# A change to a kernel

A Trainium2 kernel in Tile for eight cores. Each change is traced through the code before it is run; then its result is given, and at the end why.

## The inputs

From the reference program:

~~~python
D_MODEL = 2048
BATCH = 1
SEQ = 128
DEPTH = 1
DEC_BATCH = 1
DEC_SEQ = 512
PAST_LEN = 128
GRID_W = 64
N_MOD = 6
EPS = 1e-6
DN_HEADS = 8
DN_DK = 128
DN_DV = 128
DN_CHUNK = 64
CONV_K = 3
QK_W = DN_HEADS * DN_DK
V_W = DN_HEADS * DN_DV
GM_GROUPS = 8
GM_CH = 128
GM_WIDTH = GM_GROUPS * GM_CH
GM_CHUNK = 128
N_IN = 2 * QK_W + 2 * V_W + 4 * DN_HEADS + 2 * GM_WIDTH + 2 * D_MODEL
PEER_HEADS = 8
PEER_NKEYS = 128
PEER_EXPERTS = PEER_NKEYS * PEER_NKEYS
PEER_DKEY = 256
PEER_TOPK = 16
PEER_TOKEN_BLOCK = 128
kernel_name = "hybrid_deltanet_gmlp_peer_diffusion_step"
_drawn_inputs = setup_float32
def setup_float32(seed: int = 0) -> dict:
    key = jax.random.key(0)
    ks = jax.random.split(key, 32)
    f32 = jnp.float32
    L, D = DEPTH, D_MODEL
    nrm = lambda k, shape, scale: jax.random.normal(k, shape, f32) * scale
    dt = jnp.exp(jax.random.uniform(ks[11], (L, 2, DN_HEADS), f32, np.log(1e-3), np.log(1e-1)))
    return {
        'x_prompt': nrm(ks[0], (BATCH, SEQ, D), 1.0),
        'x_sample': nrm(ks[1], (DEC_BATCH, DEC_SEQ, D), 1.0),
        'state_delta': nrm(ks[2], (DEC_BATCH, DEPTH, 2, DN_HEADS, DN_DK, DN_DV), DN_DK ** -0.5),
        'c': nrm(ks[3], (DEC_BATCH, D), 1.0),
        'c_ctx': nrm(ks[4], (D,), 1.0),
        'w_mod': nrm(ks[5], (L, D, N_MOD * D), D ** -0.5),
        'b_mod': nrm(ks[6], (L, N_MOD * D), 0.02),
        'norm_mix': 1.0 + nrm(ks[7], (L, D), 0.02),
        'w_in': nrm(ks[8], (L, D, N_IN), D ** -0.5),
        'conv_w': nrm(ks[9], (L, CONV_K, 2 * QK_W + V_W), CONV_K ** -0.5),
        'dn_a_log': jnp.log(jax.random.uniform(ks[10], (L, 2, DN_HEADS), f32, 1.0, 16.0)),
        'dn_dt_bias': dt + jnp.log(-jnp.expm1(-dt)),
        'dn_norm': 1.0 + nrm(ks[12], (L, DN_DV), 0.02),
        'gm_norm': 1.0 + nrm(ks[13], (L, GM_WIDTH), 0.02),
        'gm_w_s': nrm(ks[14], (L, GM_GROUPS, GM_CHUNK, GM_CHUNK), GM_CHUNK ** -0.5),
        'gm_b_s': 1.0 + nrm(ks[15], (L, GM_GROUPS, GM_CHUNK), 0.02),
        'w_branch_a': nrm(ks[16], (L, V_W, D), V_W ** -0.5),
        'w_branch_b': nrm(ks[17], (L, GM_WIDTH, D), GM_WIDTH ** -0.5),
        'w_out': nrm(ks[18], (L, D, D), D ** -0.5),
        'norm_ffn': 1.0 + nrm(ks[19], (L, D), 0.02),
        'peer_w_query': nrm(ks[20], (L, D, PEER_HEADS, PEER_DKEY), D ** -0.5),
        'peer_sub_keys': nrm(ks[21], (L, PEER_HEADS, 2, PEER_NKEYS, PEER_DKEY // 2), (PEER_DKEY // 2) ** -0.5),
        'peer_u': nrm(ks[22], (L, PEER_EXPERTS, D), D ** -0.5),
        'peer_v': nrm(ks[23], (L, PEER_EXPERTS, D), PEER_HEADS ** -0.5),
        'norm_final': 1.0 + nrm(ks[24], (D,), 0.02),
    }
def setup_float32(seed=0):
    import zlib
    import numpy as np
    out = dict(_drawn_inputs(seed))
    spreads = {}
    factors = {'dn_norm': 22.505,
     'gm_norm': 20.016,
     'gm_b_s': 22.832,
     'norm_ffn': 10.89,
     'norm_final': 8.146}
    for name, (base, spread) in spreads.items():
        noise = np.random.default_rng([zlib.crc32(name.encode()), seed]).standard_normal(out[name].shape)
        drawn = base * np.exp(spread * noise) if base else spread * noise
        out[name] = __import__('jax').numpy.asarray(drawn.astype(out[name].dtype))
    for name, factor in factors.items():
        out[name] = (out[name] * factor).astype(out[name].dtype)
    return out
def setup_inputs():
    return {k: jnp.asarray(v).astype(jnp.bfloat16) for k, v in setup_float32(0).items()}
~~~

## The kernel

This version passes the check below. Parts that the changes do not touch are left out, as marked.

~~~python
import numpy as np
import ml_dtypes
import concourse.bass as bass
import concourse.tile as tile
from concourse import mybir
from concourse.kernels.custom_comms.mesh import tile_mesh_einops_device
DEBUG = False
F32 = mybir.dt.float32
BF = mybir.dt.bfloat16
U32 = mybir.dt.uint32
ACT = mybir.ActivationFunctionType
ALU = mybir.AluOpType
# ... lines 13 to 16 left out
def input_shard_spec():
    return {
        "x_prompt": (None, None, C8),
        "x_sample": (None, None, C8),
        "state_delta": (None, None, None, C8, None, None),
        "norm_mix": (None, C8),
        "norm_ffn": (None, C8),
        "norm_final": (C8,),
        "gm_norm": (None, C8),
        "gm_w_s": (None, C8, None, None),
        "gm_b_s": (None, C8, None),
        "dn_a_log": (None, None, C8),
        "dn_dt_bias": (None, None, C8),
        "w_branch_a": (None, None, C8),
        "w_branch_b": (None, None, C8),
        "w_out": (None, None, C8),
        "peer_w_query": (None, None, C8, None),
        "peer_sub_keys": (None, C8, None, None, None),
        "peer_u": (None, C8, None),
        "peer_v": (None, C8, None),
    }
def _pos_table():
    rows = 8
    r, col = np.meshgrid(np.arange(rows, dtype=np.float32), np.arange(64, dtype=np.float32), indexing="ij")
    freq = (1.0 / (np.float32(10000.0) ** (np.arange(512, dtype=np.float32) / np.float32(512)))).astype(np.float32)
    def enc(p):
        ang = p.reshape(-1, 1) * freq
        return np.concatenate([np.sin(ang), np.cos(ang)], axis=-1)
    return np.concatenate([enc(r), enc(col)], axis=-1).astype(np.float32)
def kernel(tc, ins, outs):
    nc = tc.nc
# ... lines 48 to 53 stand in the diff
            return
        d = nc.dram_tensor("dbg_" + name, list(shape), dt)
        if not isinstance(ap, (list, tuple)):
            nc.sync.dma_start(out=d[tuple(slice(None) for _ in shape)], in_=ap)
            return
        for h, (a, b) in enumerate(((0, 384), (384, 640))):
            nc.sync.dma_start(out=d[tuple(slice(None) for _ in shape[:-1]) + (slice(a, b),)], in_=ap[h])
    j = np.arange(128)
    ident = np.eye(128, dtype=np.float32)
    tu = (j[:, None] <= j[None, :]).astype(np.float32)
    tl = (j[:, None] >= j[None, :]).astype(np.float32)
    constf = np.concatenate([ident, tu, tl, np.ones((128, 128), np.float32)], axis=1)
    lv = []
    for lvl in range(7):
        b = 1 << lvl
        mf = ((j[None, :] // b) % 2 == 1) & (j[:, None] // b == j[None, :] // b - 1)
        lv.append(mf)
    masks = [m for m in lv] + [m.T for m in lv] + [tu, tl, -30000.0 * (1 - tu), -30000.0 * (1 - tl)]
    iota = np.broadcast_to(j[None, :].astype(np.float32), (128, 128))
# ... lines 73 to 76 left out
    cb_d = nc.inline_tensor(np.ascontiguousarray(constb), name="cb")
    pos_d = nc.inline_tensor(_pos_table(), name="posemb")
    hsel_d = nc.inline_tensor(np.ascontiguousarray(np.broadcast_to(np.eye(8, dtype=np.float32)[:, None, :], (8, 128, 8))), name="hsel")
    import contextlib
    es = contextlib.ExitStack()
    with es:
# ... lines 83 to 87 left out
        def iv():
            return ps.tile([128, 1024], F32, name="iv", tag="iv", bufs=2)
# ... lines 90 to 93 left out
        def sm(dt=F32):
            return ps.tile([128, 512 if dt == F32 else 1024], dt, name="sm", tag="sm", bufs=2)
# ... lines 96 to 99 left out
                tc, out, in_, repeat=repeat, rearrange=rearrange, sizes=sizes, replica_groups=GROUPS, stream=stream
            )
        d_ = nc.sync.dma_start
        cf = con.tile([128, 4, 128], F32, name="cf_s")
        cb = con.tile([128, 4, 128], BF, name="cb_s")
        hsel = con.tile([128, 8], F32, name="hsel_s")
        epsc = con.tile([128, 2], F32, name="epsc")
        mhalf = con.tile([128, 8], F32, name="mhalf")
        V.memset(mhalf[:], -0.5)
        V.memset(epsc[:, 0:1], EPS)
        identF, tuF, tlF, onesF = (cf[:, i, :] for i in range(4))
        identB, onesB, b128, iotaB = (cb[:, i, :] for i in range(4))
        p1s = contextlib.ExitStack()
        p1 = p1s.enter_context(tc.sbuf_pool(name="p1", bufs=1))
        p0s = contextlib.ExitStack()
        p0 = p0s.enter_context(tc.sbuf_pool(name="p0", bufs=1))
        def f640():
# ... lines 117 to 123 stand in the diff
        posb = p0.tile([128, 4, 256], F32, name="posb")
        xb = p0.tile([128, 5, 256], BF, name="xb")
        d_(out=posb[:], in_=pos_d[:, bass.ds(pid * 256, 256)].rearrange("(c p) d -> p c d", p=128))
        d_(out=xb[:, 1:5, :], in_=I["x_sample"][0].rearrange("(c p) d -> p c d", p=128))
        d_(out=xb[:, 0, :], in_=I["x_prompt"][0])
        crow = p0.tile([32, 128], BF, name="crow")
# ... lines 130 to 140 stand in the diff
            t = w8("wmod")
            d_(out=t[:], in_=wm[:, bass.ds(pid * 256 + i * 2048, 256)].rearrange("(k p) n -> p k n", p=128))
            return t
        wmods = {}
        wmods[1] = load_wmod(1)
        wmods[0] = load_wmod(0)
        wi = I["w_in"][0]
        def load_w(name, off, n, t=None):
            if t is None:
# ... lines 150 to 155 stand in the diff
        S.activation(junk[:], xb[:, 0, :], ACT.Square, accum_out=ss1[:, 0:1])
        for g in range(2):
            V.tensor_tensor(
                out=x0[:, 1 + 2 * g : 3 + 2 * g, :], in0=xb[:, 1 + 2 * g : 3 + 2 * g, :], in1=posb[:, 2 * g : 2 * g + 2, :], op=ALU.add
            )
            for c in (1 + 2 * g, 2 + 2 * g):
                S.activation(junk[:], x0[:, c, :], ACT.Square, accum_out=ss1[:, c : c + 1])
# ... lines 163 to 183 stand in the diff
            pst = fl()
            for m in range(2):
                for k in range(16):
                    T.matmul(
                        pst[:, m * 4 : m * 4 + 4],
                        lhsT=t[:, k, m * 128 : (m + 1) * 128],
                        rhs=cmat[:, k, :],
                        start=(k == 0),
                        stop=(k == 15),
# ... lines 193 to 199 stand in the diff
        x0T = [per.tile([128, 2, n], F32, name="x0T" + "AB"[h]) for h, n in enumerate((384, 256))]
        for m in range(2):
            pt = iv()
            for c in range(5):
                T.transpose(pt[:, c * 128 : (c + 1) * 128], x0[:, c, m * 128 : (m + 1) * 128], identF)
            for h, (a, b) in enumerate(HF):
                V.tensor_copy(x0T[h][:, m, :], pt[:, a:b])
        def rstd_cols(pool, ssg, n, nm, sqrt=False):
            sst = pool.tile([128, n], F32, name="sst" + nm)
            V.tensor_reduce(out=sst[:], in_=ssg[:].rearrange("p r c -> p c r"), axis=AX.X, op=ALU.add)
            S.activation(sst[:], sst[:], ACT.Sqrt, bias=epsc[:, 0:1], scale=1.0 / 2048)
            V.reciprocal(sst[:], sst[:])
            return sst
        def split(pool, col, n, nm):
            t = pool.tile([128, 2, n], BF, name="sp" + nm)
            V.tensor_copy(t[:, 0, :], col)
            V.tensor_tensor(out=t[:, 1, :], in0=col, in1=t[:, 0, :], op=ALU.subtract)
            return t
        def bcast_rows(dst, col, cs, rhs, extra=None):
            for n, c in enumerate(cs):
                o = dst[:, n * 128 : (n + 1) * 128]
                for q in range(2):
                    T.matmul(
                        o, lhsT=col[:, q, c : c + 1].broadcast_to([128, 128]), rhs=rhs,
                        start=(q == 0), stop=(q == 1 and extra is None),
                    )
                if extra is not None:
                    T.matmul(o, lhsT=identB, rhs=extra, start=False, stop=True)
        for i in (1, 0):
            do_mod(i)
# ... lines 230 to 236 stand in the diff
        hall = gab(per, lambda n: [128, 8, 2, n], "hall")
        def modulate(dst, x, rstd, cs, h, A, ish, pool, last=None):
            n = HF[h][1] - HF[h][0]
            rr = fl()
            bcast_rows(rr, rstd, cs, identB)
            for m in (1, 0):
                xn = last[m] if last is not None else pool.tile([128, 384], F32, name="xn", tag="xn", bufs=2)
                V.tensor_tensor(out=xn[:, 0:n], in0=x[h][:, m, :], in1=rr[:, 0:n], op=ALU.mult)
                for a, b, k in seg[h]:
                    if m == 0:
                        V.tensor_scalar(
                            out=dst[:, m, a:b], in0=xn[:, a:b], scalar1=A[:, m, k : k + 1], scalar2=modc[:, ish, m, k : k + 1],
                            op0=ALU.mult, op1=ALU.add,
                        )
                    else:
                        S.activation(
                            dst[:, m, a:b], xn[:, a:b], ACT.Identity, scale=A[:, m, k : k + 1], bias=modc[:, ish, m, k : k + 1]
                        )
# ... lines 255 to 298 stand in the diff
        wmods[2] = load_wmod(2)
        wmods[3] = load_wmod(3)
        def proj(W, c0, src, evac, nk=16):
            for h, (a, b) in enumerate(HF):
                pt = fl()
                n = b - a
                for k in range(nk):
                    rhs = src[h][:, k // 2, k % 2, :] if nk == 16 else src[h][:, k, :]
                    T.matmul(pt[:, 0:n], lhsT=W[:, k, c0 : c0 + 128], rhs=rhs, start=(k == 0), stop=(k == nk - 1))
                evac(pt[:, 0:n], h, a, b)
        def conv(W, s, dt):
            pre = f640()
            for a in (0, 129, 642):
                V.memset(pre[:, a : a + 1], 0.0)
            def ev(pt, h, a, b):
                if h == 0:
                    S.copy(pre[:, 1:129], pt[:, 0:128])
                    S.copy(pre[:, 130:386], pt[:, 128:384])
                else:
                    S.copy(pre[:, 386:642], pt)
            proj(W, 0, hall, ev)
            y = f640()[:, 0:641]
            V.tensor_scalar(out=y, in0=pre[:, 0:641], scalar1=cols[:, 14 + s : 15 + s], scalar2=None, op0=ALU.mult)
            V.scalar_tensor_tensor(
                out=y, in0=pre[:, 1:642], scalar=cols[:, 17 + s : 18 + s], in1=y, op0=ALU.mult, op1=ALU.add
            )
            V.scalar_tensor_tensor(
                out=y, in0=pre[:, 2:643], scalar=cols[:, 20 + s : 21 + s], in1=y, op0=ALU.mult, op1=ALU.add
# ... lines 327 to 330 left out
            V.scalar_tensor_tensor(out=o[:, 0:128], in0=th[:, 0:128], scalar=1.0, in1=y[:, 0:128], op0=ALU.add, op1=ALU.mult)
            V.scalar_tensor_tensor(
                out=o[:, 128:640], in0=th[:, 129:641], scalar=1.0, in1=y[:, 129:641], op0=ALU.add, op1=ALU.mult
            )
            return o[:, 0:640]
        cps2 = sm(BF)
        T.transpose(cps2[:, 0:15], rows[0:15, :], identB[0:15, 0:15])
        V.tensor_copy(cols[:, 14:29], cps2[:, 0:15])
        V.tensor_scalar(out=cols[:, 28:29], in0=cols[:, 28:29], scalar1=0.5, scalar2=None, op0=ALU.mult)
        kT = conv(wk, 1, BF)
        gp = sm()
        for c in range(5):
            h, o = (0, c) if c < 3 else (1, c - 3)
            for k in range(16):
                T.matmul(
                    gp[:, c * 32 : c * 32 + 32], lhsT=hall[h][:, k // 2, k % 2, o * 128 : (o + 1) * 128], rhs=wsm[:, k, :],
# ... lines 347 to 349 left out
        V.tensor_tensor(
            out=g32[:], in0=gp[:, 0:160].rearrange("p (a b) -> p a b", b=8),
            in1=hsel[:].unsqueeze(1).broadcast_to([128, 20, 8]), op=ALU.mult,
        )
        g4 = p1.tile([128, 5, 4], F32, name="g4")
        V.tensor_reduce(out=g4[:].rearrange("p c q -> p (c q)"), in_=g32[:], axis=AX.X, op=ALU.add)
        dtf = p1.tile([128, 2], F32, name="dtf")
        V.tensor_copy(dtf[:], dtb)
        ea = p1.tile([128, 2], F32, name="ea")
        S.activation(ea[:], alog, ACT.Exp)
# ... lines 360 to 362 left out
        V.tensor_scalar(out=beta[:], in0=beta[:], scalar1=0.5, scalar2=0.5, op0=ALU.mult, op1=ALU.add)
# ... lines 364 to 366 left out
        for d in range(2):
            V.tensor_scalar(out=za[:, d, :], in0=g4[:, :, 2 + d], scalar1=dtf[:, d : d + 1], scalar2=None, op0=ALU.add)
        V.scalar_tensor_tensor(out=zb[:], in0=za[:], scalar=-1.0, in1=za[:], op0=ALU.mult, op1=ALU.max)
        S.activation(zb[:], zb[:], ACT.Exp, scale=-1.0)
        S.activation(zb[:], zb[:], ACT.Ln, bias=1.0)
        V.tensor_scalar(out=za[:], in0=za[:], scalar1=0.0, scalar2=None, op0=ALU.max)
        V.tensor_tensor(out=za[:], in0=za[:], in1=zb[:], op=ALU.add)
# ... lines 374 to 377 left out
        gcp = sm()
# ... lines 379 to 385 left out
        kss = sm()
# ... lines 387 to 389 left out
        V.tensor_scalar(out=rsk[:], in0=kss[:, 0:5], scalar1=4.0 * EPS, scalar2=None, op0=ALU.add)
        G.tensor_tensor(out=rsk[:], in0=rsk[:], in1=mhalf[:, 0:5], op=ALU.pow)
        bk = p1.tile([128, 2, 5], F32, name="bk")
        V.tensor_tensor(out=bk[:], in0=beta[:], in1=rsk[:].unsqueeze(1).broadcast_to([128, 2, 5]), op=ALU.mult)
        def c5(t):
            return t.rearrange("p (c n) -> p c n", c=5)
        def b5(m):
            return m.unsqueeze(1).broadcast_to([128, 5, 128])
        def csl(c):
            return slice(c * 128, (c + 1) * 128)
        kk = iv()
        for c in range(5):
            T.matmul(kk[:, csl(c)], lhsT=kT[:, csl(c)], rhs=kT[:, csl(c)], start=True, stop=True)
        kks = p1.tile([128, 640], F32, name="kks")
        V.tensor_tensor(out=c5(kks[:]), in0=c5(kk[:, 0:640]), in1=rsk[:].unsqueeze(2).broadcast_to([128, 5, 128]), op=ALU.mult)
        NT, QT, qg, XT, X, vb, kdec, nkg, er, dec = [{} for _ in range(10)]
        ngc = p1.tile([128, 2, 5], F32, name="ngc")
        V.tensor_scalar(out=ngc[:], in0=gc[:, 0:2, :], scalar1=-1.0, scalar2=None, op0=ALU.mult)
        ggs = [split(p1, gg[:, d, :], 5, f"g{d}") for d in range(2)]
        bks = [split(p1, bk[:, d, :], 5, f"b{d}") for d in range(2)]
        for d in range(2):
            gr = iv()
            bcast_rows(gr, ggs[d], range(5), incl[d], nmask[d])
            dec[d] = p1.tile([128, 640], BF, name=f"dec{d}")
            for c in range(5):
                S.activation(dec[d][:, csl(c)], gr[:, csl(c)], ACT.Exp, bias=ngc[:, d, c : c + 1])
        for d in range(2):
            br = iv()
            bcast_rows(br, bks[d], range(5), identB)
            nt = f640()[:, 0:640]
            V.tensor_tensor(out=nt, in0=kks[:], in1=dec[d][:], op=ALU.mult)
            NT[d] = p1.tile([128, 640], BF, name=f"NT{d}")
# ... lines 422 to 427 stand in the diff
                T.transpose(pt[:, csl(c)], src[:, csl(c)], identB)
            t = p1.tile([128, 5, 128], BF, name=nm)
            if eng is S:
                S.copy(t[:].rearrange("p c d -> p (c d)"), pt[:, 0:640])
            else:
                V.tensor_copy(t[:].rearrange("p c d -> p (c d)"), pt[:, 0:640])
            return t
        egl = p1.tile([128, 2, 5], F32, name="egl")
        S.activation(egl[:], gc[:, 2:4, :], ACT.Exp)
        kdc = p1.tile([128, 2, 5], F32, name="kdc")
        V.tensor_tensor(out=kdc[:], in0=gc[:, 2:4, :], in1=gc[:, 0:2, :], op=ALU.subtract)
        S.activation(kdc[:], kdc[:], ACT.Exp)
        V.tensor_tensor(out=kdc[:], in0=kdc[:], in1=rsk[:].unsqueeze(1).broadcast_to([128, 2, 5]), op=ALU.mult)
        nbg = p1.tile([128, 2, 5], F32, name="nbg")
        S.activation(nbg[:], gc[:, 0:2, :], ACT.Exp)
        V.scalar_tensor_tensor(out=nbg[:], in0=nbg[:], scalar=-1.0, in1=bk[:], op0=ALU.mult, op1=ALU.mult)
        bh = p1.tile([128, 2, 5], F32, name="bh")
        V.tensor_scalar(out=bh[:], in0=beta[:], scalar1=0.5, scalar2=None, op0=ALU.mult)
# ... lines 446 to 500 stand in the diff
        S.activation(qsq[:], q_, ACT.Square)
        qs = sm()
        for c in range(5):
            T.matmul(qs[:, c : c + 1], lhsT=qsq[:, csl(c)], rhs=b128[:, 0:1], start=True, stop=True)
        rsq = p1.tile([128, 5], F32, name="rsq")
        V.tensor_scalar(out=rsq[:], in0=qs[:, 0:5], scalar1=4.0 * 128 * EPS, scalar2=None, op0=ALU.add)
        G.tensor_tensor(out=rsq[:], in0=rsq[:], in1=mhalf[:, 0:5], op=ALU.pow)
        qr = iv()
        bcast_rows(qr, split(p1, rsq[:], 5, "q"), range(5), identB)
        qT = p1.tile([128, 640], BF, name="qT")
        V.tensor_tensor(out=qT[:], in0=q_, in1=qr[:, 0:640], op=ALU.mult)
        kq = iv()
        for c in range(5):
            T.matmul(kq[:, csl(c)], lhsT=kT[:, csl(c)], rhs=qT[:, csl(c)], start=True, stop=True)
        kqs = p1c.tile([128, 640], F32, name="kqs")
        for c in range(5):
            S.activation(kqs[:, csl(c)], kq[:, csl(c)], ACT.Copy, scale=rsk[:, c : c + 1])
        for d in range(2):
            gr = iv()
            bcast_rows(gr, ggs[d], range(5), incl[d])
# ... lines 521 to 523 left out
            G.tensor_tensor(out=QT[d][:], in0=kqs[:], in1=dec[d][:], op=ALU.mult)
            qg[d] = p1c.tile([128, 640], BF, name=f"qg{d}")
            G.tensor_tensor(out=qg[d][:], in0=qT[:], in1=er[d][:], op=ALU.mult)
        WT, us, Wn, MT, vn, Sb, Sf = [{} for _ in range(7)]
        sfin = con.tile([128, 2, 128], BF, name="sfin")
        order = [[1, 2, 3, 4], [4, 3, 2, 1]]
        for d in range(2):
            lo = min(order[d][:3])
            pw = iv()
            for c in order[d][:3]:
                T.matmul(pw[:, csl(c - 1)], lhsT=XT[d][:, csl(c)], rhs=nkg[d][:, c, :], start=True, stop=True)
            Wn[d] = p1c.tile([128, 512], BF, name=f"Wn{d}")
            sl = slice((lo - 1) * 128, (lo + 2) * 128)
            S.copy(Wn[d][:, sl], pw[:, sl])
            pu = iv()
            for c in range(5):
                T.matmul(pu[:, csl(c)], lhsT=XT[d][:, csl(c)], rhs=vb[d][:, c, :], start=True, stop=True)
            us[d] = p1c.tile([128, 640], BF, name=f"us{d}")
            V.tensor_copy(us[d][:], pu[:, 0:640])
            pm = sm()
            for c in order[d][:3]:
                T.matmul(pm[:, csl(c - 1)], lhsT=Wn[d][:, csl(c - 1)], rhs=kdec[d][:, c, :], start=True, stop=True)
            MT[d] = p1c.tile([128, 512], BF, name=f"MT{d}")
            S.copy(MT[d][:, sl], pm[:, sl])
        for i in range(3):
            for d in range(2):
                c = order[d][i]
                sb = s0b[:, d, :] if i == 0 else Sb[d, i][:]
                if i == 0:
                    Sb[d, 0] = s0b[:, d, :]
                p_ = sm()
                T.matmul(p_[:, 0:128], lhsT=kdec[d][:, c, :], rhs=us[d][:, csl(c)], start=True, stop=False)
                T.matmul(p_[:, 0:128], lhsT=MT[d][:, csl(c - 1)], rhs=sb, start=False, stop=True)
                sprev = s0b[:, d, :] if i == 0 else Sf[d, i][:]
                Sb[d, i + 1] = p1c.tile([128, 128], BF, name=f"Sb{d}{i}")
                V.scalar_tensor_tensor(
                    out=Sb[d, i + 1][:], in0=sprev, scalar=egl[:, d, c : c + 1], in1=p_[:, 0:128], op0=ALU.mult, op1=ALU.add
                )
                if i < 2:
                    Sf[d, i + 1] = p1c.tile([128, 128], F32, name=f"Sf{d}{i}")
                    V.scalar_tensor_tensor(
                        out=Sf[d, i + 1][:], in0=sprev, scalar=egl[:, d, c : c + 1], in1=p_[:, 0:128], op0=ALU.mult, op1=ALU.add
                    )
        for d in range(2):
            pt = iv()
            for c in range(1, 5):
                T.matmul(pt[:, csl(c - 1)], lhsT=nkg[d][:, c, :], rhs=XT[d][:, csl(c)], start=True, stop=True)
            WT[d] = p1c.tile([128, 512], BF, name=f"WT{d}")
            S.copy(WT[d][:], pt[:, 0:512])
        for d in range(2):
            pv = iv()
            vn[d] = p1c.tile([128, 512], BF, name=f"vn{d}")
            for i in range(4):
                c = order[d][i]
                sl = csl(c - 1)
                sb = Sb[d, 0] if i == 0 else Sb[d, i][:]
                T.matmul(pv[:, sl], lhsT=XT[d][:, csl(c)], rhs=vb[d][:, c, :], start=True, stop=False)
# ... lines 581 to 583 left out
            else:
                S.copy(vn[d][:], pv[:, 0:512])
            pf = sm()
            T.matmul(pf[:, 0:128], lhsT=kdec[d][:, 0, :], rhs=us[d][:, 0:128], start=True, stop=True)
            V.tensor_copy(sfin[:, d, :], pf[:, 0:128])
        op_ = iv()
        for c in range(5):
            cs = csl(c)
            lst = []
            for d in range(2):
# ... lines 594 to 596 left out
                lst.append((vn[d][:, csl(c - 1)] if c else us[d][:, 0:128], QT[d][:, cs]))
# ... lines 598 to 603 left out
        ops = sm()
        for c in range(5):
            T.matmul(ops[:, c : c + 1], lhsT=osq[:, csl(c)], rhs=onesB[:, 0:1], start=True, stop=True)
        ors = p1c.tile([128, 5], F32, name="ors")
        V.tensor_scalar(out=ors[:], in0=ops[:, 0:5], scalar1=1.0 / 128, scalar2=EPS, op0=ALU.mult, op1=ALU.add)
        G.tensor_tensor(out=ors[:], in0=ors[:], in1=mhalf[:, 0:5], op=ALU.pow)
        orr = iv()
        bcast_rows(orr, split(p1c, ors[:], 5, "o"), range(5), identB)
        V.tensor_tensor(out=osb, in0=osb, in1=orr[:, 0:640], op=ALU.mult)
# ... lines 613 to 616 left out
        nc.sync.dma_start_transpose(out=UT0[:], in_=I["peer_u"][0, 0:512, :])
        sz = p1c.tile([128, 640], F32, name="sz")
        def ev_z(pt, h, a, b):
            th = p1c.tile([128, 384], F32, name="zth", tag="zth", bufs=2)
            S.activation(th[:, 0 : b - a], pt, ACT.Tanh, scale=0.5)
            V.scalar_tensor_tensor(out=sz[:, a:b], in0=th[:, 0 : b - a], scalar=1.0, in1=pt, op0=ALU.add, op1=ALU.mult)
# ... lines 623 to 634 left out
        V.tensor_reduce(out=sst2[:], in_=ssg2[:].rearrange("p r c -> p c r"), axis=AX.X, op=ALU.add)
        V.tensor_scalar(out=sst2[:], in0=sst2[:], scalar1=1.0 / 1024, scalar2=EPS, op0=ALU.mult, op1=ALU.add)
        G.tensor_tensor(out=sst2[:], in0=sst2[:], in1=mhalf[:, 0:5], op=ALU.pow)
        wst = p1c.tile([128, 128], BF, name="wst")
        pt = sm(BF)
        T.transpose(pt[:, 0:128], wsn, identB)
        V.tensor_copy(wst[:], pt[:, 0:128])
        mxp = iv()
        for c in range(5):
            V.tensor_scalar(out=gvTok[:, c, :], in0=gvTok[:, c, :], scalar1=sst2[:, c : c + 1], scalar2=None, op0=ALU.mult)
            T.matmul(mxp[:, csl(c)], lhsT=gvTok[:, c, :], rhs=wst[:], start=True, stop=True)
        mx = f640()[:, 0:640]
        V.scalar_tensor_tensor(
            out=c5(mx), in0=c5(mxp[:, 0:640]), scalar=cols[:, 27:28], in1=b5(bsrow), op0=ALU.mult, op1=ALU.add
# ... lines 649 to 657 left out
        for h, (a, b) in enumerate(HF):
            V.scalar_tensor_tensor(
                out=oT[h][:], in0=osb[:, a:b], scalar=cols[:, 28:29], in1=sz[:, a:b], op0=ALU.mult, op1=ALU.mult
# ... lines 661 to 668 left out
        d_(out=wb, in_=I["w_branch_b"][0].rearrange("(k p) n -> p k n", p=128))
        d_(out=wa, in_=I["w_branch_a"][0].rearrange("(k p) n -> p k n", p=128))
        wmods[4] = load_wmod(4)
        wo = w8("wo")
        d_(out=wo[:], in_=I["w_out"][0].rearrange("(k p) n -> p k n", p=128))
        wmods[5] = load_wmod(5)
        wqy = w8("wqy")
        d_(out=wqy[:], in_=I["peer_w_query"][0, :, 0].rearrange("(k p) n -> p k n", p=128))
        def gate(nm, W):
            tg[nm] = per.tile([128, 2, 640], BF, name="tg" + nm)
            for m in range(2):
                proj(W, m * 128, hall, lambda pt, h, a, b, m=m: S.activation(tg[nm][:, m, a:b], pt, ACT.Tanh, scale=0.5))
# ... lines 681 to 685 left out
        def ev_b(m):
            return lambda pt, h, a, b: V.scalar_tensor_tensor(
                out=tg["b"][:, m, a:b], in0=tg["b"][:, m, a:b], scalar=1.0, in1=pt, op0=ALU.add, op1=ALU.mult
# ... lines 689 to 691 left out
        V.tensor_scalar(out=modc[:, 2, :, :], in0=modc[:, 2, :, :], scalar1=0.5, scalar2=None, op0=ALU.mult)
        A2 = con.tile([128, 2, 2], F32, name="A2")
        for m in range(2):
            V.tensor_scalar(
                out=A2[:, m, :], in0=modc[:, 4, m, :], scalar1=1.0, scalar2=cols[:, 23 + m : 24 + m], op0=ALU.add, op1=ALU.mult
# ... lines 697 to 706 left out
        for h, (a, b) in enumerate(HF):
            n = b - a
            for m in range(2):
# ... lines 710 to 715 left out
                V.scalar_tensor_tensor(
                    out=ta[:, 0:n], in0=tg["a"][:, m, a:b], scalar=1.0, in1=pt[:, 0:n], op0=ALU.add, op1=ALU.mult
                )
                V.tensor_tensor(out=mg[h][:, m, :], in0=ta[:, 0:n], in1=tg["b"][:, m, a:b], op=ALU.add)
            coll(mall[h][:], mg[h][:], "a", repeat="R p m t -> S p R m t")
        def resid(dst, base, pt, m, i, h):
            for a, b, k in seg[h]:
                V.scalar_tensor_tensor(
                    out=dst[:, m, a:b], in0=pt[:, a:b], scalar=modc[:, i, m, k : k + 1], in1=base[:, m, a:b],
                    op0=ALU.mult, op1=ALU.add,
# ... lines 726 to 730 left out
        def col_sums(sq, pool, h, nm):
            pt = sm()
# ... lines 733 to 738 left out
            t = pool.tile([128, nch], F32, name="ssc" + nm)
            V.tensor_copy(t[:], pt[:, 0:nch])
            tg_ = pool.tile([128, 8, nch], F32, name="ssg" + nm)
# ... lines 742 to 760 left out
        for e in range(1, 4):
            nc.sync.dma_start_transpose(out=UT[e][:], in_=I["peer_u"][0, e * 512 : (e + 1) * 512, :])
# ... lines 763 to 773 left out
        d_(out=keyn[:], in_=I["peer_sub_keys"][0, 0].rearrange("h n k -> n h k"))
        kyT = p2.tile([128, 2, 128], BF, name="kyT")
        pt = sm(BF)
        for h in range(2):
            T.transpose(pt[:, h * 128 : (h + 1) * 128], keyn[:, h, :], identB)
# ... lines 779 to 781 left out
        for h, (a, b) in enumerate(HF):
            n = b - a
            for m in range(2):
                pt = iv()
# ... lines 786 to 790 left out
                S.copy(qq[h][:, m, :], pt[:, 0:n])
            for c in range(len(CH[h])):
                sc = p2.tile([128, 2, 128], F32, name="sc", tag="sc", bufs=3)
                scs.append(sc)
                pt = sm()
# ... lines 796 to 800 left out
                S.copy(sc[:].rearrange("p h n -> p (h n)"), pt[:, 0:256])
# ... lines 802 to 811 left out
        def top16(vals, oi, src, n, tag):
            w = p2.tile([128, n], F32, name=tag, tag=tag, bufs=1)
            V.max(out=vals[:, 0:8], in_=src)
            V.max_index(out=oi[:, 0:8], in_max=vals[:, 0:8], in_values=src)
            V.match_replace(out=w[:], in_to_replace=vals[:, 0:8], in_values=src, imm_value=-3.0e38)
# ... lines 817 to 821 left out
        for hh in range(2):
            cc = CH[hh]
            cr = slice(cc[0], cc[-1] + 1)
            for c in cc:
# ... lines 826 to 828 left out
                V.tensor_tensor(
                    out=cand[:], in0=tv[:, c, 0, :].unsqueeze(2).broadcast_to([128, 16, 16]),
                    in1=tv[:, c, 1, :].unsqueeze(1).broadcast_to([128, 16, 16]), op=ALU.add,
# ... lines 832 to 837 left out
            for h in range(2):
                for c in cc:
                    oh = p2.tile([128, 16, 16], F32, name="oh", tag="cand", bufs=1)
                    V.tensor_tensor(
                        out=oh[:], in0=iotaB[:, 0:16].unsqueeze(1).broadcast_to([128, 16, 16]),
                        in1=abf[:, h, c, :].unsqueeze(2).broadcast_to([128, 16, 16]), op=ALU.is_equal,
                    )
                    V.tensor_tensor(
                        out=oh[:], in0=oh[:], in1=tif[:, c, h, :].unsqueeze(1).broadcast_to([128, 16, 16]), op=ALU.mult
                    )
                    with nc.allow_low_precision("exact small integers"):
                        V.tensor_reduce(out=ijg[:, c, h, :], in_=oh[:], axis=AX.X, op=ALU.add)
            nch = len(cc)
            V.tensor_tensor(out=ex[:, cr], in0=best[:, cr], in1=best[:, cr, 0:1].broadcast_to([128, nch, 16]), op=ALU.subtract)
            S.activation(ex[:, cr], ex[:, cr], ACT.Exp)
            V.tensor_reduce(out=exs[:, cr], in_=ex[:, cr], axis=AX.X, op=ALU.add)
            V.reciprocal(exs[:, cr], exs[:, cr])
            V.tensor_tensor(
                out=ijg[:, cr, 2, :], in0=ex[:, cr], in1=exs[:, cr].unsqueeze(2).broadcast_to([128, nch, 16]), op=ALU.mult
# ... lines 857 to 859 left out
            for v in range(3):
                pt = sm(BF)
                for i, c in enumerate(cc):
                    T.transpose(pt[0:16, csl(i)], ijg[:, c, v, :], identB)
# ... lines 864 to 869 left out
            for t0 in range(0, nt, 4):
                pt = sm()
# ... lines 872 to 881 left out
                S.copy(Gs[hh][:, :, t0 : t0 + 4].rearrange("p i t -> p t i"), pt[:, 0:512].rearrange("p (t i) -> p t i", i=128))
# ... lines 883 to 902 left out
        for d0, w in ((0, 256), (256, 256), (512, 512), (1024, 512), (1536, 512)):
            vv = w8("vv") if w == 256 else p2b.tile([128, 16, 512], BF, name="vw", tag="ut", bufs=3)
            d_(out=vv[:], in_=I["peer_v"][0, :, d0 : d0 + w].rearrange("(e p) n -> p e n", p=128))
            vvs += [(vv, q) for q in range(0, w, 128)]
        pieces = [(0, 0, (0, 1, 2)), (1, 0, (3,)), (1, 128, (4,))]
        for pi, (h, o, cc) in enumerate(pieces):
            nch = len(cc)
            n = nch * 128
            if h == 0:
                ys = p2b.tile([128, 16, n], BF, name="ysA", tag="ga", bufs=2)[:]
                yr = per.tile([128, 8, 2, n], BF, name="yrA", tag="ga", bufs=2)
                of = per.tile([128, 8, nch, 256], BF, name="ofA", tag="ga", bufs=2)
            else:
                if pi == 1:
                    ysB = p2b.tile([128, 2, 16, n], BF, name="ysB", tag="gb", bufs=2)
                ys = ysB[:, pi - 1]
                yr = p3.tile([128, 8, 2, n], BF, name=f"yr{pi}")
                of = per.tile([128, 8, nch, 256], BF, name=f"of{pi}", tag="gb", bufs=2)
            for dt_ in range(16):
# ... lines 922 to 927 left out
                S.copy(ys[:, dt_, :], pt[:, 0:n])
            coll(yr[:], ys, "a", rearrange="R p (S m) t -> S p R m t")
# ... lines 930 to 933 left out
            tp = [iv() for _ in range(2)]
            for m in range(2):
                pt = sm()
                for r in range(8):
                    T.matmul(pt[:, 0:n], lhsT=identB, rhs=yr[:, r, m, :], start=(r == 0), stop=(r == 7))
                for a, b, k in sg_:
                    V.scalar_tensor_tensor(
                        out=xf[:, m, a:b], in0=pt[:, a:b], scalar=modc[:, 5, m, k : k + 1], in1=x1[h][:, m, o + a : o + b],
                        op0=ALU.mult, op1=ALU.add,
                    )
                S.activation(xfq[:, m, :], xf[:, m, :], ACT.Square)
                V.tensor_scalar(out=xf[:, m, :], in0=xf[:, m, :], scalar1=cols[:, 25 + m : 26 + m], scalar2=None, op0=ALU.mult)
                for c in range(nch):
                    T.transpose(tp[m][:, csl(c)], xf[:, m, csl(c)], identF)
                V.tensor_copy(oz[:, :, m, :], tp[m][:, 0:n].rearrange("p (c d) -> p c d", d=128))
            pt = sm()
            for c in range(nch):
                for m in range(2):
                    T.matmul(pt[:, c : c + 1], lhsT=xfq[:, m, csl(c)], rhs=onesB[:, 0:1], start=(m == 0), stop=(m == 1))
# ... lines 953 to 958 left out
            for i, c in enumerate(cc):
                V.tensor_scalar(out=of[:, :, i, :], in0=of[:, :, i, :], scalar1=rstd3[:, i : i + 1], scalar2=None, op0=ALU.mult)
                dst = outs[0][0] if c == 0 else outs[1][0, (c - 1) * 128 : c * 128, :]
                nc.sync.dma_start(out=dst.rearrange("p (r n) -> p r n", r=8), in_=of[:, :, i, :])
~~~

## The check

Each version is built for the chip and then run in the instruction-level simulator with its race detector on. The run must end, and the outputs must be finite and agree with the reference within bounds. A version can fail by a data race, a semaphore race, a deadlock, NaN or inf, wrong values, a read of memory that it has not written, or a refusal by the build. The simulator fills memory that was never written with NaN and refuses most reads of bytes that still belong to an earlier tile. Tile gives a tile its slot at its first write; tiles of one tag take their slots in the order in which the code first writes them, while other ready work may be reordered; a deadlock over slots is found when the kernel is built.

## Change 1, to the kernel above

~~~diff
--- before.py
+++ after.py
@@ -48,6 +48,7 @@
     V, S, G, T = nc.vector, nc.scalar, nc.gpsimd, nc.tensor
     I = {k: v for k, v in ins.items()}
     pid = nc.sync.partition_id()
+    gpid = nc.gpsimd.partition_id()
     dbg = {}
     def dump(name, ap, shape, dt):
         if not DEBUG:
@@ -117,7 +118,8 @@
             return p1.tile([128, 643], F32, name="f640", tag="f640", bufs=5)
         def w8(name):
             return per.tile([128, 16, 256], BF, name=name, tag="w8", bufs=3)
-        chl = p1.tile([32, 2, 128], BF, name="chl", tag="w4", bufs=3)
+        chi = p1.tile([32, 128], BF, name="chi", tag="w4", bufs=3)
+        clo = p1.tile([32, 128], BF, name="clo", tag="cb2", bufs=1)
         ssg1 = p0.tile([128, 8, 5], F32, name="ssg1")
         hmA = p1.tile([128, 2, 384], BF, name="hmA", tag="w4", bufs=3)
         hmB = p1.tile([128, 2, 256], BF, name="hmB", tag="w4", bufs=3)
@@ -130,11 +132,10 @@
         d_(out=crow[0:16, :], in_=I["c_ctx"].rearrange("(k p) -> k p", p=128))
         d_(out=crow[16:32, :], in_=I["c"].rearrange("o (k p) -> (o k) p", p=128))
         d_(out=cb[:], in_=cb_d[:, 0:512].rearrange("p (a b) -> p a b", b=128))
-        rowa = p0.tile([14, 128], BF, name="rowa")
+        rowa = p0.tile([7, 256], BF, name="rowa")
         bm = I["b_mod"][0].rearrange("(i n) -> i n", n=2048)
-        for m in range(2):
-            d_(out=rowa[6 * m : 6 * m + 6, :], in_=bm[:, bass.ds(pid * 256 + m * 128, 128)])
-        d_(out=rowa[12:14, :], in_=I["norm_mix"].rearrange("o (m p) -> (o m) p", p=128))
+        d_(out=rowa[0:6, :], in_=bm[:, bass.ds(pid * 256, 256)])
+        d_(out=rowa[6:7, :], in_=I["norm_mix"][:, :])
         d_(out=cf[:], in_=cf_d[:, :].rearrange("p (a b) -> p a b", b=128))
         wm = I["w_mod"][0]
         def load_wmod(i):
@@ -150,6 +151,17 @@
                 t = w8(name) if n == 256 else p1.tile([128, 16, n], BF, name=name, tag="w4", bufs=3)
             d_(out=t[:], in_=wi[:, bass.ds(pid * n + off, n)].rearrange("(k p) n -> p k n", p=128))
             return t
+        g_ = nc.gpsimd.dma_start
+        lt = p1.tile([128, 520], BF, name="smallrows")
+        rows = lt[0:15, 0:128]
+        dtb, alog = lt[:, 512:514], lt[:, 514:516]
+        wsn, bsrow = lt[:, 256:384], lt[:, 384:512]
+        cw = I["conv_w"][0]
+        g_(out=rows[0:9, :], in_=cw.rearrange("t (s c) -> (t s) c", c=1024)[:, bass.ds(gpid * 128, 128)])
+        g_(out=rows[9:11, :], in_=I["norm_ffn"].rearrange("o (m p) -> (o m) p", p=128))
+        g_(out=rows[11:13, :], in_=I["norm_final"].rearrange("(m p) -> m p", p=128))
+        g_(out=rows[13:14, :], in_=I["gm_norm"][:, :])
+        g_(out=rows[14:15, :], in_=I["dn_norm"][:, :])
         x0 = p0.tile([128, 5, 256], F32, name="x0")
         junk = p1.tile([128, 256], F32, name="junk")
         ss1 = p0.tile([128, 5], F32, name="ss1")
@@ -163,21 +175,33 @@
         V.tensor_copy(x0[:, 0, :], xb[:, 0, :])
         coll(ssg1[:], ss1[:], "a", repeat="R p c -> S p R c")
         csil = p0.tile([32, 128], F32, name="csil")
-        chi, clo = chl[:, 0, :], chl[:, 1, :]
         S.activation(csil[:], crow[:], ACT.Tanh, scale=0.5)
         V.scalar_tensor_tensor(out=csil[:], in0=csil[:], scalar=1.0, in1=crow[:], op0=ALU.add, op1=ALU.mult)
         V.tensor_scalar(out=csil[:], in0=csil[:], scalar1=0.5, scalar2=None, op0=ALU.mult)
-        V.tensor_copy(chi, csil[:])
-        V.tensor_tensor(out=clo, in0=csil[:], in1=chi, op=ALU.subtract)
+        V.tensor_copy(chi[:], csil[:])
+        V.tensor_tensor(out=clo[:], in0=csil[:], in1=chi[:], op=ALU.subtract)
         cps = sm(BF)
-        T.transpose(cps[:, 0:32], chi, identB[0:32, 0:32])
-        T.transpose(cps[:, 32:64], clo, identB[0:32, 0:32])
-        T.transpose(cps[:, 64 : 64 + 14], rowa[0:14, :], identB[0:14, 0:14])
+        T.transpose(cps[:, 0:32], chi[:], identB[0:32, 0:32])
+        T.transpose(cps[:, 32:64], clo[:], identB[0:32, 0:32])
+        for m in range(2):
+            T.transpose(cps[:, 64 + 8 * m : 71 + 8 * m], rowa[:, m * 128 : (m + 1) * 128], identB[0:7, 0:7])
         wk = load_w("wk", 1024, 128)
+        cb2 = p1.tile([128, 18, 128], BF, name="cb2", tag="cb2", bufs=1)
+        d_(out=cb2[:], in_=cb_d[:, 512:2816].rearrange("p (a b) -> p a b", b=128))
+        lvm = [[cb2[:, d * 7 + l, :] for l in range(7)] for d in range(2)]
+        incl = [cb2[:, 14, :], cb2[:, 15, :]]
+        nmask = [cb2[:, 16, :], cb2[:, 17, :]]
+        g_(out=hsel[:], in_=hsel_d[bass.ds(gpid, 1), :, :].rearrange("o p c -> (o p) c"))
+        g_(out=dtb, in_=I["dn_dt_bias"].rearrange("o a b -> o (a b)").broadcast_to([128, 2]))
+        g_(out=alog, in_=I["dn_a_log"].rearrange("o a b -> o (a b)").broadcast_to([128, 2]))
+        s0b = p1.tile([128, 2, 128], BF, name="s0b")
+        g_(out=s0b[:], in_=I["state_delta"][0, 0, :, 0].rearrange("d k v -> k d v"))
+        g_(out=wsn, in_=I["gm_w_s"][0, 0])
+        g_(out=bsrow, in_=I["gm_b_s"][0].broadcast_to([128, 128]))
         cmat = con.tile([128, 16, 4], BF, name="cmat")
         V.tensor_copy(cmat[:].rearrange("p k a -> p a k"), cps[:, 0:64].rearrange("p (a k) -> p a k", k=16))
         cols = con.tile([128, 32], F32, name="cols")
-        V.tensor_copy(cols[:, 0:14], cps[:, 64 : 64 + 14])
+        V.tensor_copy(cols[:, 0:14].rearrange("p (m i) -> p m i", m=2), cps[:, 64:80].rearrange("p (m i) -> p m i", m=2)[:, :, 0:7])
         modc = con.tile([128, 6, 2, 2], F32, name="modc")
         def do_mod(i):
             t = wmods[i]
@@ -193,7 +217,7 @@
                     )
             for m in range(2):
                 V.tensor_scalar(
-                    out=modc[:, i, m, :], in0=pst[:, m * 4 : m * 4 + 2], scalar1=cols[:, 6 * m + i : 6 * m + i + 1],
+                    out=modc[:, i, m, :], in0=pst[:, m * 4 : m * 4 + 2], scalar1=cols[:, 7 * m + i : 7 * m + i + 1],
                     scalar2=None, op0=ALU.add,
                 )
                 V.tensor_tensor(out=modc[:, i, m, :], in0=modc[:, i, m, :], in1=pst[:, m * 4 + 2 : m * 4 + 4], op=ALU.add)
@@ -230,7 +254,7 @@
         A1 = con.tile([128, 2, 2], F32, name="A1")
         for m in range(2):
             V.tensor_scalar(
-                out=A1[:, m, :], in0=modc[:, 1, m, :], scalar1=1.0, scalar2=cols[:, 12 + m : 13 + m], op0=ALU.add, op1=ALU.mult
+                out=A1[:, m, :], in0=modc[:, 1, m, :], scalar1=1.0, scalar2=cols[:, 7 * m + 6 : 7 * m + 7], op0=ALU.add, op1=ALU.mult
             )
         rstd1 = split(p0, rstd_cols(p0, ssg1, 5, "1")[:], 5, "1")
         seg = [[(0, 128, 0), (128, 384, 1)], [(0, 256, 1)]]
@@ -255,44 +279,17 @@
         for h, hm in enumerate((hmA, hmB)):
             last = None
             if h:
-                last = [p1.tile([128, 384], F32, name="xnl", tag=t, bufs=1) for t in ("lt", "cb2")]
+                last = [p1.tile([128, 384], F32, name="xnl", tag="lt", bufs=1), p0.tile([128, 384], F32, name="xnm")]
             modulate(hm, x0T, rstd1, CH[h], h, A1, 0, p0, last)
             coll(hall[h][:], hm[:], "a", repeat="R p m t -> S p R m t")
-        for _ in range(2):
-            pt = iv()
-            for r in range(9):
-                T.matmul(pt[:, 0:512], lhsT=identB, rhs=cb[:].rearrange("p a b -> p (a b)"), start=True, stop=True)
+        pt = iv()
+        for r in range(14):
+            T.matmul(pt[:, 0:384], lhsT=identB, rhs=hmA[:, r % 2, :], start=True, stop=True)
         dump("hall", [hall[0][:], hall[1][:]], [128, 8, 2, 640], BF)
         p0s.close()
         p1c = p1s.enter_context(tc.sbuf_pool(name="p1c", bufs=1))
-        lt = p1.tile([128, 1024], BF, name="lt", tag="lt", bufs=1)
-        wsm = lt[:, 0:512].rearrange("p (k n) -> p k n", n=32)
-        d_(out=wsm, in_=wi[:, 4096:4128].rearrange("(k p) n -> p k n", p=128))
-        rows = lt[0:16, 512:640]
-        cw = I["conv_w"][0]
-        for tap in range(3):
-            d_(
-                out=rows[3 * tap : 3 + 3 * tap, :],
-                in_=cw[tap].rearrange("(s c) -> s c", c=1024)[:, bass.ds(pid * 128, 128)],
-            )
-        d_(out=hsel[:], in_=hsel_d[bass.ds(pid, 1), :, :].rearrange("o p c -> (o p) c"))
-        dtb, alog = lt[:, 640:642], lt[:, 642:644]
-        d_(out=dtb, in_=I["dn_dt_bias"].rearrange("o a b -> o (a b)").broadcast_to([128, 2]))
-        d_(out=alog, in_=I["dn_a_log"].rearrange("o a b -> o (a b)").broadcast_to([128, 2]))
-        d_(out=rows[9:11, :], in_=I["norm_ffn"].rearrange("o (m p) -> (o m) p", p=128))
-        d_(out=rows[11:13, :], in_=I["norm_final"].rearrange("(m p) -> m p", p=128))
-        d_(out=rows[13:14, :], in_=I["gm_norm"][:, :])
-        d_(out=rows[14:15, :], in_=I["dn_norm"][:, :])
-        cb2 = p1.tile([128, 18, 128], BF, name="cb2", tag="cb2", bufs=1)
-        d_(out=cb2[:], in_=cb_d[:, 512:2816].rearrange("p (a b) -> p a b", b=128))
-        lvm = [[cb2[:, d * 7 + l, :] for l in range(7)] for d in range(2)]
-        incl = [cb2[:, 14, :], cb2[:, 15, :]]
-        nmask = [cb2[:, 16, :], cb2[:, 17, :]]
-        s0b = p1.tile([128, 2, 128], BF, name="s0b", tag="s0b", bufs=1)
-        d_(out=s0b[:], in_=I["state_delta"][0, 0, :, 0].rearrange("d k v -> k d v"))
-        wsn, bsrow = lt[:, 644:772], lt[:, 772:900]
-        d_(out=wsn, in_=I["gm_w_s"][0, 0])
-        d_(out=bsrow, in_=I["gm_b_s"][0].broadcast_to([128, 128]))
+        wsm = p1.tile([128, 16, 32], BF, name="wsm", tag="lt", bufs=1)
+        d_(out=wsm[:], in_=wi[:, 4096:4128].rearrange("(k p) n -> p k n", p=128))
         wv = load_w("wv", 2048, 128)
         wq = load_w("wq", 0, 128)
         wga = load_w("wga", 6176, 256)
@@ -422,6 +419,45 @@
             V.tensor_tensor(out=NT[d][:], in0=nt, in1=br[:, 0:640], op=ALU.mult)
         def half(t, b, s):
             return t.rearrange("p (n two b) -> p two n b", two=2, b=b)[:, s]
+        for d in range(2):
+            ct = p1.tile([128, 640], BF, name="ct", tag="ct", bufs=4)
+            V.tensor_tensor(out=c5(ct[:]), in0=c5(NT[d][:]), in1=b5(lvm[d][0]), op=ALU.mult)
+            XT[d] = p1.tile([128, 640], BF, name=f"XT{d}")
+            V.tensor_tensor(out=c5(XT[d][:]), in0=b5(identB), in1=c5(ct[:]), op=ALU.subtract)
+            pt = iv()
+            for c in range(5):
+                T.matmul(pt[:, csl(c)], lhsT=ct[:, csl(c)], rhs=identB, start=True, stop=True)
+            X[d] = p1.tile([128, 640], BF, name=f"X{d}")
+            V.tensor_tensor(out=c5(X[d][:]), in0=b5(identB), in1=c5(pt[:, 0:640]), op=ALU.subtract)
+        for l in range(1, 7):
+            b = 1 << l
+            for d in range(2):
+                ct = p1.tile([128, 640], BF, name="ct", tag="ct", bufs=4)
+                (V if l < 3 else G).tensor_tensor(out=c5(ct[:]), in0=c5(NT[d][:]), in1=b5(lvm[d][l]), op=ALU.mult)
+                yp = iv()
+                for c in range(5):
+                    T.matmul(yp[:, csl(c)], lhsT=ct[:, csl(c)], rhs=X[d][:, csl(c)], start=True, stop=True)
+                ys = p1.tile([128, 640], BF, name="ys", tag="ys", bufs=2)
+                S.copy(ys[:], yp[:, 0:640])
+                zt = sm()
+                for c in range(5):
+                    T.matmul(
+                        zt[:, c * 64 : c * 64 + 64], lhsT=ys[:, csl(c)], rhs=half(XT[d][:, csl(c)], b, 1 - d), start=True, stop=True
+                    )
+                if l < 6:
+                    z_ = sm()
+                    for c in range(5):
+                        T.matmul(
+                            z_[:, c * 64 : c * 64 + 64], lhsT=XT[d][:, csl(c)], rhs=half(ys[:, csl(c)], b, d), start=True, stop=True
+                        )
+                    V.tensor_tensor(
+                        out=half(X[d][:], b, d), in0=half(X[d][:], b, d), in1=z_[:, 0:320].rearrange("p (n b) -> p n b", b=b),
+                        op=ALU.subtract,
+                    )
+                V.tensor_tensor(
+                    out=half(XT[d][:], b, 1 - d), in0=half(XT[d][:], b, 1 - d),
+                    in1=zt[:, 0:320].rearrange("p (n b) -> p n b", b=b), op=ALU.subtract,
+                )
         def tok_major(src, nm, eng):
             pt = ps.tile([128, 1024], BF, name="flb", tag="fl", bufs=2)
             for c in range(5):
@@ -446,55 +482,10 @@
         kTok = tok_major(kT, "kTok", S)
         vTok = tok_major(conv(wv, 2, BF), "vTok", S)
         for d in range(2):
-            vb[d] = p1.tile([128, 5, 128], BF, name=f"vb{d}")
-            kdec[d] = p1.tile([128, 5, 128], BF, name=f"kdec{d}")
-            nkg[d] = p1.tile([128, 5, 128], BF, name=f"nkg{d}")
-            for c in range(5):
-                for dst, src, sc in ((nkg, kTok, nbg), (vb, vTok, bh)):
-                    V.tensor_scalar(
-                        out=dst[d][:, c, :], in0=src[:, c, :], scalar1=sc[:, d, c : c + 1], scalar2=None, op0=ALU.mult
-                    )
-            G.tensor_tensor(
-                out=kdec[d][:], in0=kTok[:], in1=kdc[:, d, :].unsqueeze(2).broadcast_to([128, 5, 128]), op=ALU.mult
-            )
-        for d in range(2):
-            ct = p1.tile([128, 640], BF, name="ct", tag="ct", bufs=4)
-            V.tensor_tensor(out=c5(ct[:]), in0=c5(NT[d][:]), in1=b5(lvm[d][0]), op=ALU.mult)
-            XT[d] = p1.tile([128, 640], BF, name=f"XT{d}")
-            V.tensor_tensor(out=c5(XT[d][:]), in0=b5(identB), in1=c5(ct[:]), op=ALU.subtract)
-            pt = iv()
-            for c in range(5):
-                T.matmul(pt[:, csl(c)], lhsT=ct[:, csl(c)], rhs=identB, start=True, stop=True)
-            X[d] = p1.tile([128, 640], BF, name=f"X{d}")
-            V.tensor_tensor(out=c5(X[d][:]), in0=b5(identB), in1=c5(pt[:, 0:640]), op=ALU.subtract)
-        for l in range(1, 7):
-            b = 1 << l
-            for d in range(2):
-                ct = p1.tile([128, 640], BF, name="ct", tag="ct", bufs=4)
-                (V if l < 3 else G).tensor_tensor(out=c5(ct[:]), in0=c5(NT[d][:]), in1=b5(lvm[d][l]), op=ALU.mult)
-                yp = iv()
-                for c in range(5):
-                    T.matmul(yp[:, csl(c)], lhsT=ct[:, csl(c)], rhs=X[d][:, csl(c)], start=True, stop=True)
-                ys = p1.tile([128, 640], BF, name="ys", tag="ys", bufs=2)
-                S.copy(ys[:], yp[:, 0:640])
-                zt = sm()
-                for c in range(5):
-                    T.matmul(
-                        zt[:, c * 64 : c * 64 + 64], lhsT=ys[:, csl(c)], rhs=half(XT[d][:, csl(c)], b, 1 - d), start=True, stop=True
-                    )
-                if l < 6:
-                    z_ = sm()
-                    for c in range(5):
-                        T.matmul(
-                            z_[:, c * 64 : c * 64 + 64], lhsT=XT[d][:, csl(c)], rhs=half(ys[:, csl(c)], b, d), start=True, stop=True
-                        )
-                    V.tensor_tensor(
-                        out=half(X[d][:], b, d), in0=half(X[d][:], b, d), in1=z_[:, 0:320].rearrange("p (n b) -> p n b", b=b),
-                        op=ALU.subtract,
-                    )
-                V.tensor_tensor(
-                    out=half(XT[d][:], b, 1 - d), in0=half(XT[d][:], b, 1 - d),
-                    in1=zt[:, 0:320].rearrange("p (n b) -> p n b", b=b), op=ALU.subtract,
+            for dst, src, sc, nm in ((nkg, kTok, nbg, "nkg"), (vb, vTok, bh, "vb"), (kdec, kTok, kdc, "kdec")):
+                dst[d] = p1.tile([128, 5, 128], BF, name=f"{nm}{d}")
+                G.tensor_tensor(
+                    out=dst[d][:], in0=src[:], in1=sc[:, d, :].unsqueeze(2).broadcast_to([128, 5, 128]), op=ALU.mult
                 )
         q_ = conv(wq, 0, F32)
         qsq = p1.tile([128, 640], BF, name="qsq", tag="sqq", bufs=2)
~~~

### Trace

1. The diff, hunk by hunk.
- `gpid`: a partition id on the gpsimd engine.
- `chl` splits into `chi` (tag `w4`) and `clo` (tag `cb2`, bufs=1).
- `rowa` goes from [14,128] to [7,256], with two loads.
- Small operands load early through `g_`, into the new `smallrows` tile [128,520] BF. The `cb2` constants also load early.
- Two 7-row transposes go to `cps` columns 64 and 72, and `cols[:, 0:14]` is filled through a strided read.
- Bias and norm indices change to `7*m+i` and `7*m+6`.
- The second `last` tile moves to `p0` as `xnm`. Warm-up matmuls read `hmA`. `wsm` becomes its own tile on tag `lt`.
- The inversion block moves above `tok_major`; `nkg`, `vb` and `kdec` are all made on gpsimd.

2. `rowa`. `rowa[0:6, :]` receives `bm[:, pid*256 : +256]`, 6 by 256. `rowa[6:7, :]` receives the sharded `norm_mix`, [1,256]. All 7 rows and 256 columns are written. For m=0 the transpose reads [7,128] and writes columns 64..70; for m=1 it writes 72..78. The identity is 7 by 7, matching the contraction.

3. Does the odd count of 7 damage a neighbour? The Trainium skill's PSUM page says a 2-byte PE transpose writes pairs as 4-byte words, and a last unpaired slot is joined with zero. Column 64 is byte 128, so the words are (64,65)...(70,71), and 71 becomes zero. Column 72 is byte 144, aligned, and its last word is (78,79). Stride 8 leaves 71 and 79 as padding. The read `cps[:, 64:80]`, viewed with i=8 and cut by `[:, :, 0:7]`, takes 64..70 and 72..78 only. Nothing lost is read, and the `chi`/`clo` columns 0..63 end on a word boundary.

4. `cols`. The destination view is m=2, i=7, so column 7m+i holds row i, half m. For i=0,m=0 this is column 0; i=5,m=1 gives 12; norm_mix sits at 6 and 13. `do_mod` reads `7*m+i`, and `A1` reads `7*m+6`. Column 14 onward is still filled by `cols[:, 14:29]` from `cps2`. The indices agree.

5. `clo` on tag `cb2`. First writes in code order: `V.tensor_tensor(out=clo[:]...)`, then the DMA into `cb2`. With one slot, the `cb2` load waits for the transpose that reads `clo`. Can the sync queue block itself there? That transpose needs `csil`, from `crow`, and `identB`, from `cb`; both loads are written earlier on sync. `rowa` is also earlier. No later sync DMA feeds it, so no cycle. The old `xnl` user of the tag is gone, so `cb2` has no later rival among the printed lines.

6. Tag `w4`, bufs=3, among the printed lines: `chi`, `wk`, `hmA`, `hmB`, `wv`, `wq`. `hmB` takes `chi`'s slot after its transpose. `wv` needs `hmA` released, now by the collective and the 14 warm-up matmuls. Those matmuls need `hmA` and one `iv` slot, whose earlier holders (the `x0T` transposes) are drained by V copies. They do not need `wv`. No cycle forms.

7. The warm-up: `pt[:, 0:384]` with `rhs=hmA[:, r % 2, :]`, 384 columns, 1536 bytes, inside one 2 KiB bank. `modulate` with h=0 writes both m and segments 0:128 and 128:384, so every byte exists. `pt` is not read; each matmul has start=True.

8. Tag `lt`: `xnl` (1536 B), then `wsm` (16*32*2 = 1024 B). `wsm` waits for the h=1 `modulate` reads, which precede it. `xnm` is in `p0` and last read in that same call, before `p0s.close()`. Its slice 0:256 is written before the segment reads. `wsm[:, k, :]` yields [128,32], as the gate matmul expects.

9. `smallrows` names. `rows` = partitions 0..14, columns 0:128. conv rows: "t (s c) -> (t s) c" gives row 3t+s at stride 1024, 9 rows, the same order as the three removed loads. Then 9:11, 11:13, 13, 14. All 15 rows read by `rows[0:15, :]` are written. `wsn` 256:384, `bsrow` 384:512, `dtb` 512:514 and `alog` 514:516 do not overlap; 128:256 and 516:520 are unread.

10. Are the `g_` DMAs legal? The dtypes match on both sides (BF to BF, `hsel` F32 to F32); the destinations are SBUF. The dynamic offsets use `gpid`, taken on the engine that issues them. The destination tiles share no printed tag, so they wait on no slot. Each consumer reads the same tile object later, so Tile orders it on the DMA's semaphore.

11. Inversion moved. It reads `NT[d]`, `lvm`, `identB`, `c5`, `b5`, `half`, all defined or written above. It writes `X`, `XT`, `ct`, `ys`. PSUM use is `iv` and `sm`; at l=1 d=0 it holds `yp`, then `zt`, `z_` in the two `sm` slots. At l=6 `z_` is skipped. `kss` and `gcp` have been taken out by their printed readers (`rsk`) or by lines left out. For level l the halves are the same expressions as in the removed block, so values hold. `tok_major` uses tag `fl`, apart from this.

12. The scaling loop. `G.tensor_tensor(out=dst[d][:], in0=src[:], in1=sc[:, d, :].unsqueeze(2)...)`: `kTok` and `vTok` are SBUF BF [128,5,128], while `nbg`, `bh`, `kdc` are SBUF F32 [128,2,5]. No PSUM operand, which the skill's GPSIMD page forbids. The products equal the old ones: `nkg`=kTok*nbg, `vb`=vTok*bh, `kdec`=kTok*kdc. Successive products do not read each other's output, and each partition stays with its own core.

13. Space. In `p1`, `smallrows` adds 1040 B and `lt` drops from 2048 to 1536, net about +0.5 KiB. `p0` gains 1536 + 256 B and is closed before `p1c` opens. The total cannot be formed from the printed lines; the growth is small.

14. Weighing. No step yields a fault. The riskiest new access is the odd-width transpose pair into `cps`, closed by stride 8 and the `[:, :, 0:7]` read; next is `clo` sharing the `cb2` slot, closed by its producers all being earlier on sync. Residual risk lies in the unformed space total and in left-out lines. The forecast is that the version passes.

Verdict before the run: it passes the check (chance of passing: 86 in 100).

### Result

The version passed the check.

## Why change 1 passed

A near version deadlocked:

~~~text
concourse.bass_interp.DeadlockException: Deadlock detected!
Tile xnl_318 (needed by I-327, InstTensorTensor from kernel.py::268) is waiting for a slot of tag 'lt' of pool 'p1' (bufs=1); all of that tag's slots are held by lt_142.
Tile wq_358 (needed by I-359, InstDMACopy from kernel.py::152) is waiting for a slot of tag 'w4' of pool 'p1' (bufs=3); all of that tag's slots are held by hmB_124, wk_177, wv_356.
If the tiles on a line above must be live at the same time, raise bufs= for their tag or give some of them another tag.
[cut]
~~~

From that version to this one:

~~~diff
--- before.py
+++ after.py
@@ -153,5 +153,5 @@
             return t
         g_ = nc.gpsimd.dma_start
-        lt = p1.tile([128, 520], BF, name="lt")
+        lt = p1.tile([128, 520], BF, name="smallrows")
         rows = lt[0:15, 0:128]
         dtb, alog = lt[:, 512:514], lt[:, 514:516]
~~~

The place most easily broken is the early tile `lt = p1.tile([128, 520], BF, name="smallrows")`. It passes no `tag=`, and the only line that differs from the near version is its `name`.

With `name="lt"` the message shows `lt_142` holding every slot of tag 'lt' (bufs=1), while `xnl_318` waits for one. The Python variable is `lt` in both versions, so the two runs show that the default tag follows `name=`.

That slot could not come free in time. `lt` is read late: `T.transpose(cps2[:, 0:15], rows[0:15, :], ...)`, then `dtb`, `alog`, and finally `wsn` and `bsrow` in the gMLP part. `xnl` is needed for `hmB`, hence for `hall[1]`. The `wsn` transpose takes an `sm` tile that comes after `gp`, whose matmuls read `hall`, so the release stands behind the tile that waits (likely; the message gives no full cycle). The message's second line follows: `wq_358` waits on `w4`, held by `hmB_124`, `wk_177` and `wv_356`, as `hmB` is unfinished.

With `smallrows`, tag `lt` holds only `xnl` and then `wsm`. `xnl`'s last reads are in the h=1 `modulate`, before `wsm`'s load in code order, so one slot is enough.

On a chip. No chip run of this version is shown, and a pass in the simulator leaves that open.

The trace in hindsight. The forecast was right. Step 10 decided it with "The destination tiles share no printed tag", and step 8 listed the users of `lt` as `xnl`, then `wsm`. Together they close the real risk, but neither says that the name `smallrows` is what keeps the long-lived rows out of tag `lt`.

Step 14 put "the odd-width transpose pair into `cps`" first; the near version shows that the slot of `lt` was the fragile point. The sums recount, before padding: 1040 + 1536 - 2048 = +528 B in `p1`, and 1536 + 256 B in `p0`.



The result settles the space total left open in step 13. Steps 11 and 13 leaned on left-out lines for `gcp` and the pool totals.

To carry over. When a load moves earlier into a pool tile without `tag=`, check whether its `name` equals a tag already used in that pool, and whether its last read comes after another tile of that tag must be written.
